# A change to a kernel

A Trainium2 kernel in Tile. Each change is traced through the code before it is run; then its result is given, and at the end why.

## The inputs

From the reference program:

~~~python
D_MODEL = 2048
BATCH = 1
SEQ = 256
DEPTH = 1
MLSTM_WIDTH = D_MODEL // 2
MLSTM_HEADS = 4
MLSTM_V_DIM = MLSTM_WIDTH // MLSTM_HEADS
MLSTM_QK_DIM = MLSTM_V_DIM // 2
MLSTM_CHUNK = 64
CONV_WIDTH = 4
S5_WIDTH = D_MODEL - MLSTM_WIDTH
S5_GROUP = 16
S5_GROUPS = S5_WIDTH // S5_GROUP
S5_STATE = 64
DT_MIN = 1e-3
DT_MAX = 1e-1
D_MIX = MLSTM_WIDTH + S5_WIDTH
QK_COLS = 2 * MLSTM_HEADS * MLSTM_QK_DIM
V_COLS = MLSTM_HEADS * MLSTM_V_DIM
O_COLS = MLSTM_WIDTH
GATE_COLS = MLSTM_HEADS
IN_COLS = QK_COLS + V_COLS + O_COLS + 2 * GATE_COLS + S5_WIDTH
D_FF = ((8 * D_MODEL // 3 + 255) // 256) * 256
EPS = 1e-6
kernel_name = "macaron_mlstm_s5_hybrid"
~~~

The reference program's inputs, by name, type and shape:

~~~text
x: float32 [1, 256, 2048]
ffn1_norm: float32 [1, 2048]
ffn1_w1: float32 [1, 2048, 5632]
ffn1_w3: float32 [1, 2048, 5632]
ffn1_w2: float32 [1, 5632, 2048]
mix_norm: float32 [1, 2048]
w_in: float32 [1, 2048, 4104]
conv_w: float32 [1, 4, 1024]
conv_b: float32 [1, 1024]
b_i: float32 [1, 4]
b_f: float32 [1, 4]
mlstm_norm: float32 [1, 1024]
lam_re: float32 [1, 64, 64]
lam_im: float32 [1, 64, 64]
log_dt: float32 [1, 64]
b_re: float32 [1, 64, 64, 16]
b_im: float32 [1, 64, 64, 16]
c_re: float32 [1, 64, 16, 64]
c_im: float32 [1, 64, 16, 64]
d_skip: float32 [1, 64, 16]
w_glu: float32 [1, 1024, 1024]
b_glu: float32 [1, 1024]
w_out: float32 [1, 2048, 2048]
ffn2_norm: float32 [1, 2048]
ffn2_w1: float32 [1, 2048, 5632]
ffn2_w3: float32 [1, 2048, 5632]
ffn2_w2: float32 [1, 5632, 2048]
final_norm: float32 [2048]
~~~

## The kernel

This version passes the check below. Parts that the changes do not touch are left out, as marked.

~~~python
from contextlib import ExitStack
import concourse.bass as bass
import concourse.tile as tile
from concourse import mybir
from concourse._compat import with_exitstack
from concourse.masks import make_identity
F32 = mybir.dt.float32
F32R = mybir.dt.float32r
AF = mybir.ActivationFunctionType
ALU = mybir.AluOpType
AX = mybir.AxisListType
PSUM = bass.MemoryType.PSUM
DRAM = bass.MemoryType.DRAM
P = 128
S = 256
TT = S // P
D = 2048
DFF = 5632
KD = D // P
NC = 512
KK = 2
FCH = DFF // NC
HALVES = (6, 5)
H = 4
DV = 256
L = 64
NCK = S // L
QK0, V0, O0, U0 = 0, 1024, 2048, 3080
GATE0 = 3072
GW = 36
NPAIR = 32
NJ = 8
HC = S // 2
EPS = 1e-6
S5_RATE = 0.69
AHEAD = 2
WIDE = 1088
WARM = 7
MAGIC = 12582912.0
LOG2E = 1.4426950408889634
LN2_HI, LN2_LO = 0.693359375, -2.12194440054690583e-4
INV2PI = 0.15915494309189535
TWO_PI = 6.283185307179586476925286766559
def _two_pi_parts():
    import math
    parts, rest = [], TWO_PI
    for bits in (8, 8, 8):
        e = math.floor(math.log2(abs(rest)))
        step = 2.0 ** (e - bits + 1)
        part = math.trunc(rest / step) * step
        parts.append(part)
        rest -= part
    parts.append(rest + 2.4492935982947064e-16)
    return parts
class _Layer:
    def __init__(self, ctx, tc, a, out):
        self.ctx, self.tc, self.nc, self.a, self.out = ctx, tc, tc.nc, a, out
        self.hooks = []
        self.bg = []
        self.rate = 1
        self.credit = 0
        self.steps = self.plan()
        self.ahead = []
    def pool(self, name, bufs=1, space=None, ctx=None):
        kw = {"space": space} if space is not None else {}
        if space is None:
            kw["reuse_waits"] = "tile"
        return (ctx or self.ctx).enter_context(self.tc.tile_pool(name=name, bufs=bufs, **kw))
    def after(self, steps, fn):
        self.hooks.append([steps, fn])
    def tick(self):
# ... lines 72 to 83 left out
    def drain_bg(self):
        while self.bg:
            self.bg.pop(0)()
    def bank(self):
        return self.tp.tile([P, 512], F32, name="tpb")
    def pair(self):
        return [self.acc.tile([P, 512], F32, name="accb") for _ in range(TT)]
    def plan(self):
        steps = []
        def add(name, ks, c0, n=NC):
            steps.extend((name, k, KK, c0, n) for k in ks[::KK])
        def ffn(l):
            c0 = 0
            for n in HALVES:
                for c in range(c0, c0 + n):
                    add(f"ffn{l}_w1", range(KD), c * NC)
                    add(f"ffn{l}_w3", range(KD), c * NC)
                for o in range(3 if l == 2 and c0 else 4):
                    add(f"ffn{l}_w2", range(4 * c0, 4 * (c0 + n)), o * NC)
                c0 += n
        ffn(1)
        for c in range(2):
# ... lines 106 to 121 left out
        return steps
    def weights(self, name, k, kk, c0, n):
        while self.steps and len(self.ahead) <= AHEAD:
            step = self.steps.pop(0)
            self.ahead.append((step, self.fetch(*step)))
        step, w = self.ahead.pop(0)
        assert step == (name, k, kk, c0, n), (step, name, k, kk, c0, n)
        return w
    def fetch(self, name, k, kk, c0, n):
        nc = self.nc
        view = self.wview(name)
        raw = self.wraw.tile([P, KK * NC], F32, name="wraw")[:, :kk * n]
        nc.sync.dma_start(out=raw.rearrange("p (k n) -> p k n", n=n), in_=view[:, k:k + kk, c0:c0 + n])
        hi = self.whi.tile([P, KK * NC], F32R, name="whi")[:, :kk * n]
        nc.scalar.copy(hi, raw)
        lo = self.wlo.tile([P, KK * NC], F32R, name="wlo")[:, :kk * n]
        nc.vector.tensor_sub(lo, raw, hi.bitcast(F32))
        return hi.rearrange("p (k n) -> p k n", n=n), lo.rearrange("p (k n) -> p k n", n=n)
    def step_tok(self, acc, xs, part, w, n, first, last):
        nc = self.nc
        wh, wl = w
        todo, late = [], []
        for kk, (k, _) in enumerate(part):
            xh, xl = xs(k)
            for t in range(TT):
# ... lines 147 to 151 left out
        for t, x, wt in todo:
            left.pop(0)
            nc.tensor.matmul(acc[t][:, :n], lhsT=x, rhs=wt, start=first and t not in seen,
                             stop=last and t not in left)
            seen.add(t)
    def gemm_tok(self, acc, xs, view, ks, c0, n, first=True, last=True):
        for i in range(0, len(ks), KK):
            part = ks[i:i + KK]
            w = self.weights(view, part[0][1], len(part), c0, n)
            self.step_tok(acc, xs, part, w, n, first and i == 0, last and i + KK >= len(ks))
            self.tick()
    def start(self, acc, view, gain):
        W = lambda i: self.weights(view, i * KK, KK, 0, NC)
        M = lambda i, w: self.step_tok(acc, self.xs, [(i * KK, 0), (i * KK + 1, 0)], w, NC, i == 0, i == 7)
        T = lambda c, halves=(0, 1): self.transpose_x(c, gain, halves)
        ET = mybir.EngineType
        with self.tc.manual_schedule(engines={ET.PE, ET.Activation, ET.DVE}):
            self.load_x(0, 0, NC // 2)
            T(0, (0,))
            self.ahead.append((self.steps[0], self.fetch(*self.steps.pop(0))))
            self.load_x(0, NC // 2, NC)
            T(0, (1,))
            self.ahead.append((self.steps[0], self.fetch(*self.steps.pop(0))))
            self.load_x(1)
            for i in range(8):
                M(i, W(i))
                if i % 2 == 0 and i < 6:
                    T(i // 2 + 1)
                if i % 2 == 0 and i < 4:
                    self.load_x(i // 2 + 2)
                if i >= 4:
                    self.sumsq(i - 4)
        self.finish_rstd()
    def gemm_ch(self, acc, xs, view, nk, c0):
        nc = self.nc
        for k0 in range(0, nk, KK):
            wh, wl = self.weights(view, k0, KK, c0, NC)
            kw = dict(skip_group_check=True)
            o = lambda nt: acc[nt // 2][:, (nt % 2) * S:(nt % 2 + 1) * S]
            ns = lambda nt: slice(nt * P, (nt + 1) * P)
            for kk in range(KK):
                xh, xl = xs(k0 + kk)
                for nt in range(4):
                    st = k0 + kk == 0 and nt % 2 == 0
                    nc.tensor.matmul(o(nt), lhsT=wh[:, kk, ns(nt)], rhs=xh, start=st, stop=False, **kw)
                    nc.tensor.matmul(o(nt), lhsT=wh[:, kk, ns(nt)], rhs=xl, start=False, stop=False, **kw)
            for kk in range(KK):
                xh, xl = xs(k0 + kk)
                sp = k0 + kk == nk - 1
                for nt in range(4):
                    nc.tensor.matmul(o(nt), lhsT=wl[:, kk, ns(nt)], rhs=xh, start=False, stop=sp, **kw)
            self.tick()
    def wview(self, name):
        return self.a[name][0].rearrange("(k p) n -> p k n", p=P)
    def setup(self):
# ... lines 207 to 211 left out
        self.whi = self.pool("whip", 3)
# ... lines 213 to 215 left out
        self.s5p = self.pool("s5p", 2)
        self.dram = self.ctx.enter_context(self.tc.tile_pool(name="s5dram", bufs=1, space=DRAM))
        self.acc = self.ctx.enter_context(self.tc.tile_pool(name="acc", bufs=4, space=PSUM))
        self.tp = self.ctx.enter_context(self.tc.tile_pool(name="tp", bufs=4, space=PSUM))
        c = self.const
        self.x = [self.xp.tile([P, TT, NC], F32, name=f"x{i}") for i in range(4)]
        xin = self.a["x"][0].rearrange("(t p) n -> p t n", p=P)
        vec0 = self.s5p.tile([KD, P], F32, name="vec0", tag="s5k0")
        nc.sync.dma_start(out=vec0, in_=self.a["ffn1_norm"][0].rearrange("(k p) -> k p", p=P))
        self.load_x = lambda i, a=0, b=NC: nc.sync.dma_start(out=self.x[i][:, :, a:b],
                                                             in_=xin[:, :, i * NC + a:i * NC + b])
        idle = self.junkp.tile([P, NC + 112], F32, name="junk")[:, :NC]
        nc.vector.memset(idle, 0.0)
        self.idle = idle.bitcast(mybir.dt.bfloat16)[:, :NC]
        self.warm(WARM)
        self.ident = c.tile([P, P], F32, name="ident")
        make_identity(nc, self.ident)
        self.ones = c.tile([P, P], F32, name="ones")
        nc.vector.memset(self.ones, 1.0)
        nc.scalar.activation(self.ones[:, 0:1], self.ones[:, 0:1], AF.Square)
        self.mhalf = c.tile([P, 72], F32, name="mhalf")[:, :8]
        nc.vector.memset(self.mhalf, -0.5)
        self.cols0 = c.tile([P, KD], F32, name="cols0")
        b = self.bank()
        nc.tensor.transpose(b[:, :KD], vec0, self.ident[:KD, :KD])
        nc.vector.tensor_copy(self.cols0, b[:, :KD])
        rows = 16 + 16 + 32 + 8 * 4
        vecs = self.s5p.tile([rows, P], F32, name="vecs", tag="s5k0")
# ... lines 244 to 257 left out
        self.cols = c.tile([P, rows], F32, name="cols")
        def late():
            b = self.bank()
            nc.tensor.transpose(b[:, :rows], vecs, self.ident[:rows, :rows])
            nc.vector.tensor_copy(self.cols, b[:, :rows])
            w = where["b_glu"]
            nc.vector.tensor_scalar(self.cols[:, w:w + 8], self.cols[:, w:w + 8], 0.5, None, op0=ALU.mult)
            w = where["mlstm_norm"]
            nc.vector.tensor_scalar(self.cols[:, w:w + 8], self.cols[:, w:w + 8], 0.5, None, op0=ALU.mult)
        self.after(6, late)
        self.col = lambda name, i: self.cols[:, where[name] + i:where[name] + i + 1]
        self.gcol = c.tile([GW, 1], F32, name="gcol")
        nc.vector.memset(self.gcol, 0.0)
        for i, name in enumerate(("b_i", "b_f")):
            nc.gpsimd.dma_start(out=self.gcol[32 * i:32 * i + H, :], in_=self.a[name][0].rearrange("(h o) -> h o", o=1))
        self.wgr = c.tile([P, KD, 2 * H], F32, name="wgr")
    def warm(self, n):
        b = self.bank()
        for i in range(n):
            self.tc.keep_in_program_order(self.nc.tensor.matmul(
                b, lhsT=self.idle[:, :P], rhs=self.idle, start=True, stop=True))
    def new_xT(self):
        self.xh = [None] * 4
        self.xl = [None] * 4
        self.ss = self.small.tile([P, TT, 5], F32, name="ss")
    def square(self, dst, src):
        junk = self.junkp.tile([P, NC], F32, name="junk")[:, :src.shape[-1]]
        return self.nc.scalar.activation(junk, src, AF.Square, accum_out=dst)
    def sumsq(self, c):
        for t in range(TT):
            self.square(self.ss[:, t, c:c + 1], self.x[c][:, t, :])
    def transpose_x(self, c, gain, halves=(0, 1)):
        nc = self.nc
        if halves[0] == 0:
            self.xh[c] = self.xTp.tile([P, 4, S], F32R, name=f"xh{c}")
            self.xl[c] = self.xTp.tile([P, 4, S], F32R, name=f"xl{c}")
        xh, xl = self.xh[c], self.xl[c]
        for half in halves:
            b = self.bank()
            for i in range(2):
                kt = half * 2 + i
                for t in range(TT):
                    o = i * S + t * P
                    nc.tensor.transpose(b[:, o:o + P], self.x[c][:, t, kt * P:(kt + 1) * P], self.ident)
            for i in range(2):
                kt = half * 2 + i
                g = gain(c * 4 + kt)
                src = b[:, i * S:(i + 1) * S]
                nc.scalar.activation(xh[:, kt, :], src, AF.Copy, scale=g)
            for i in range(2):
                kt = half * 2 + i
                g = gain(c * 4 + kt)
                src = b[:, i * S:(i + 1) * S]
                nc.vector.scalar_tensor_tensor(xl[:, kt, :], src, g, xh[:, kt, :].bitcast(F32),
                                               op0=ALU.mult, op1=ALU.subtract)
    def xs(self, k):
        return self.xh[k // 4][:, k % 4, :], self.xl[k // 4][:, k % 4, :]
    def finish_rstd(self):
        nc = self.nc
        tot = self.small.tile([P, TT], F32, name="tot")
        nc.vector.tensor_reduce(tot, self.ss[:, :, 0:4], op=ALU.add, axis=AX.X)
        ms = self.small.tile([P, TT], F32, name="ms")
        nc.vector.tensor_scalar(ms, tot, 1.0 / D, EPS, op0=ALU.mult, op1=ALU.add)
        rstd = self.small.tile([P, TT], F32, name="rstd")
        nc.gpsimd.tensor_tensor(rstd, ms, self.mhalf[:, :TT], op=ALU.pow)
        self.rstd = rstd
    def ffn(self, l, chunk_done):
        nc = self.nc
        w1, w3, w2 = (f"ffn{l}_{n}" for n in ("w1", "w3", "w2"))
        with ExitStack() as ctx:
            gp = self.pool(f"g{l}", HALVES[0], ctx=ctx)
            fp = self.pool(f"f{l}", 2, ctx=ctx)
            self.ffn_ctx(l, ctx)
            c0 = 0
            for hi_, n in enumerate(HALVES):
                gs = []
                self.rate = self.ffn1_rate if l == 1 else 1
                for c in range(n):
                    cc = c0 + c
                    ks = [(k, k) for k in range(KD)]
                    p1 = self.pair()
# ... lines 339 to 343 left out
                    for t in range(TT):
                        s.append(fp.tile([P, NC], F32, name=f"s{t}"))
# ... lines 346 to 351 left out
                    gh = gp.tile([P, 4, S], F32R, name="gh")
                    gl = gp.tile([P, 4, S], F32R, name="gl")
# ... lines 354 to 369 left out
    def tail(self, w2, gs, c0):
        nc = self.nc
        V = nc.vector
# ... lines 373 to 375 left out
        for half in range(2):
            col = c * NC + half * W
            ws = []
            for i, k0 in enumerate(range(0, n, 4)):
                raw = self.wraw.tile([P, KK * NC], F32, name="wraw")
                nc.sync.dma_start(out=raw.rearrange("p (k n) -> p k n", n=W),
                                  in_=self.wview(w2)[:, c0 * 4 + k0:c0 * 4 + k0 + 4, col:col + W])
                if half and i < 4:
                    hi = self.xTp.tile([P, 4, S], F32R, name=f"xh{i}").rearrange("p k n -> p (k n)")
                    lo = self.xTp.tile([P, 4, S], F32R, name=f"xl{i}").rearrange("p k n -> p (k n)")
                else:
                    hi = self.whi.tile([P, KK * NC], F32R, name="whi")
                    lo = self.wlo.tile([P, KK * NC], F32R, name="wlo")
# ... lines 389 to 402 left out
        for t in range(TT):
# ... lines 404 to 408 left out
            tot = self.small.tile([P, 1], F32, name=f"ftot{t}")
            V.tensor_reduce(tot, self.ss[:, t, :], op=ALU.add, axis=AX.X)
            V.tensor_scalar(tot, tot, 1.0 / D, EPS, op0=ALU.mult, op1=ALU.add)
            r = self.small.tile([P, 1], F32, name=f"frstd{t}")
# ... lines 413 to 423 left out
    def tail_mm(self, acc, ts, gs, i, n, w):
        nc = self.nc
        wh, wl = w
        gh, gl = gs[i]
        for kk in range(4):
            st, sp = i == 0 and kk == 0, i * 4 + kk == n - 1
            for t in ts:
                o = acc[t][:, :NC // 2]
                tt = slice(t * P, (t + 1) * P)
                nc.tensor.matmul(o, lhsT=gh[:, kk, tt], rhs=wh[:, kk, :], start=st, stop=False)
                nc.tensor.matmul(o, lhsT=gh[:, kk, tt], rhs=wl[:, kk, :], start=False, stop=False)
                nc.tensor.matmul(o, lhsT=gl[:, kk, tt], rhs=wh[:, kk, :], start=False, stop=sp)
# ... lines 436 to 448 left out
    def ffn_ctx(self, l, ctx):
        if l == 1:
            self.s5_params(ctx)
        else:
            nc = self.nc
            fn = self.pool("fnp", ctx=ctx).tile([P, D], F32, name="fn")
            nc.scalar.dma_start(out=fn, in_=self.a["final_norm"].partition_broadcast(P))
            self.fn = fn
    def s5_params(self, ctx):
# ... lines 458 to 460 left out
        V, G = nc.vector, nc.gpsimd
        n = [0]
        def T(w=NPAIR, dt=F32):
            n[0] += 1
            return sp.tile([P, w], dt, name=f"sp{n[0]}")
        lamrow = sp.tile([NPAIR, 2, P], F32, name="lamrow")
        ldrow = sp.tile([1, 64], F32, name="ldrow")
        braw = [sp.tile([P, NPAIR, 16], F32, name=f"braw{i}") for i in range(2)]
        craw = [sp.tile([P, NJ, 64], F32, name=f"craw{i}") for i in range(2)]
        tasks = self.bg
        def load(**kw):
            tasks.append(lambda: nc.gpsimd.dma_start(**kw))
# ... lines 473 to 485 left out
        maskh = sp.tile([P, 2], F32, name="maskh")
        maskg = sp.tile([P, 2], F32, name="maskg")
        maskq = sp.tile([P, 4], F32, name="maskq")
# ... lines 489 to 521 left out
        s1, s2, em1, sc, t0 = T(dt=I32), T(dt=I32), T(), T(), T()
        def f_dt():
            exp_parts(ld, em1, s1, s2)
            V.scalar_tensor_tensor(dt_, em1, 1.0, s1.bitcast(F32), op0=ALU.add, op1=ALU.mult)
            V.tensor_tensor(dt_, dt_, s2.bitcast(F32), op=ALU.mult)
        tasks.append(f_dt)
        s1b, s2b, em1b = T(dt=I32), T(dt=I32), T()
        def f_ea():
            V.tensor_tensor(ar, lr, dt_, op=ALU.mult)
            exp_parts(ar, em1b, s1b, s2b)
            V.tensor_tensor(sc, s1b.bitcast(F32), s2b.bitcast(F32), op=ALU.mult)
            V.scalar_tensor_tensor(ea, em1b, 1.0, s1b.bitcast(F32), op0=ALU.add, op1=ALU.mult)
            V.tensor_tensor(ea, ea, s2b.bitcast(F32), op=ALU.mult)
            V.tensor_tensor(eam1, em1b, sc, op=ALU.mult)
            V.scalar_tensor_tensor(eam1, sc, -1.0, eam1, op0=ALU.add, op1=ALU.add)
        tasks.append(f_ea)
        NA = 8 * NPAIR
        ang, nn, h2, sh, ch = T(NA), T(NA), T(NA), T(NA), T(NA)
        cosA, sinA, omc = T(NA), T(NA), T()
        av = ang.rearrange("p (m i) -> p m i", m=8)
        def f_ang():
            V.tensor_tensor(av[:, 0, :], li, dt_, op=ALU.mult)
            for m in range(1, 8):
                V.tensor_scalar(av[:, m, :], av[:, 0, :], float(2 ** m), None, op0=ALU.mult)
            V.tensor_scalar(nn, ang, INV2PI, MAGIC, op0=ALU.mult, op1=ALU.add)
            V.tensor_scalar(nn, nn, MAGIC, None, op0=ALU.subtract)
            for part in _two_pi_parts():
                V.scalar_tensor_tensor(ang, nn, -part, ang, op0=ALU.mult, op1=ALU.add)
            V.tensor_scalar(ang, ang, 0.5, None, op0=ALU.mult)
            V.tensor_tensor(h2, ang, ang, op=ALU.mult)
        tasks.append(f_ang)
        def f_sin():
            cs, f = [], 1.0
            for i in range(1, 7):
                f *= -(2 * i) * (2 * i + 1)
                cs.append(1.0 / f)
            cs = cs[::-1]
            V.tensor_scalar(sh, h2, cs[0], None, op0=ALU.mult)
            for cf in cs[1:]:
                V.scalar_tensor_tensor(sh, sh, cf, h2, op0=ALU.add, op1=ALU.mult)
            V.scalar_tensor_tensor(sh, sh, 1.0, ang, op0=ALU.add, op1=ALU.mult)
        tasks.append(f_sin)
        def f_cos():
# ... lines 565 to 570 left out
            for cf in cs[1:]:
                V.scalar_tensor_tensor(ch, ch, cf, h2, op0=ALU.add, op1=ALU.mult)
            V.tensor_scalar(ch, ch, 1.0, None, op0=ALU.add)
            V.scalar_tensor_tensor(sinA, sh, 2.0, ch, op0=ALU.mult, op1=ALU.mult)
            V.scalar_tensor_tensor(nn, sh, 2.0, sh, op0=ALU.mult, op1=ALU.mult)
# ... lines 576 to 581 left out
        self.R = self.const.tile([P, NPAIR], F32, name="R")
        def f_fac():
# ... lines 584 to 590 left out
            V.tensor_tensor(t1, t1, t2, op=ALU.add)
            V.reciprocal(t0, t1)
            V.tensor_tensor(t1, nr, lr, op=ALU.mult)
            V.tensor_tensor(t2, lbi, li, op=ALU.mult)
            V.tensor_tensor(t1, t1, t2, op=ALU.add)
            V.tensor_tensor(fr, t1, t0, op=ALU.mult)
            V.tensor_tensor(t1, lbi, lr, op=ALU.mult)
            V.tensor_tensor(t2, nr, li, op=ALU.mult)
            V.tensor_tensor(t1, t1, t2, op=ALU.subtract)
            V.tensor_tensor(fi, t1, t0, op=ALU.mult)
        tasks.append(f_fac)
        bb = [[sp.tile([P, NPAIR, 16], F32, name=f"bb{ta}{ri}") for ri in range(2)] for ta in range(2)]
        tb = sp.tile([P, NPAIR, 16], F32, name="tb")
        def cmul(dst, x, yr, yi):
            yr_, yi_ = (y.unsqueeze(2).broadcast_to([P, NPAIR, 16]) for y in (yr, yi))
            V.tensor_tensor(dst[0], x[0], yr_, op=ALU.mult)
            V.tensor_tensor(tb, x[1], yi_, op=ALU.mult)
            V.tensor_tensor(dst[0], dst[0], tb, op=ALU.subtract)
            V.tensor_tensor(dst[1], x[0], yi_, op=ALU.mult)
            V.tensor_tensor(tb, x[1], yr_, op=ALU.mult)
            V.tensor_tensor(dst[1], dst[1], tb, op=ALU.add)
        tasks.append(lambda: cmul(bb[1], braw, fr, fi))
        tasks.append(lambda: cmul(bb[0], bb[1], lbr, lbi))
        self.spill = [[self.dram.tile([P, w], F32, name=f"spill{nm}{j}") for nm, w in
                       (("rot", 1024), ("w1", 512), ("w2", 512), ("k0", 128))] for j in range(NJ)]
        def per_j(j):
# ... lines 617 to 619 left out
            tr = [st.tile([P, 4, 64], F32, name=f"tr{i}") for i in range(2)]
            def table(lo, hi):
                if lo == 0:
                    G.memset(rv[:, 0, :, 0:1], 1.0)
                    G.memset(rv[:, 1, :, 0:1], 0.0)
                for l in range(lo, hi):
                    k = 1 << l
                    pc, ps = (v[:, l + 1, ii].unsqueeze(2).broadcast_to([P, 4, k]) for v in (cv, sv))
                    for a, (u0, u1, op) in enumerate(((pc, ps, ALU.subtract), (ps, pc, ALU.add))):
                        G.tensor_tensor(tr[0][:, :, :k], rv[:, 0, :, 0:k], u0, op=ALU.mult)
                        G.tensor_tensor(tr[1][:, :, :k], rv[:, 1, :, 0:k], u1, op=ALU.mult)
                        G.tensor_tensor(rv[:, a, :, k:2 * k], tr[0][:, :, :k], tr[1][:, :, :k], op=op)
            stg = [st.tile([P, 4, 2, 2, 16], F32, name=f"stg{ri}") for ri in range(2)]
            def stage_b():
                mh = maskh.unsqueeze(1).unsqueeze(3).broadcast_to([P, 4, 2, 16])
                for ri in range(2):
                    for ta in range(2):
                        src = bb[ta][ri][:, ii, :].unsqueeze(2).broadcast_to([P, 4, 2, 16])
                        V.tensor_tensor(stg[ri][:, :, ta], src, mh, op=ALU.mult)
            stc = [st.tile([P, 2, 64], F32, name=f"stc{ri}") for ri in range(2)]
            def stage_c():
                for ri in range(2):
                    src = craw[ri][:, j, :].unsqueeze(1).broadcast_to([P, 2, 64])
                    self.tc.keep_in_program_order(V.tensor_tensor(
                        stc[ri], src, maskg.unsqueeze(2).broadcast_to([P, 2, 64]), op=ALU.mult))
            def trans():
                b = self.bank()
                for ri in range(2):
                    sv_ = stg[ri].rearrange("p (m d) t g h -> p m (d t g h)", d=2)
                    for m in range(2):
                        o = (ri * 2 + m) * P
                        nc.tensor.transpose(b[:, o:o + P], sv_[:, m, :], self.ident)
                nc.scalar.copy(w1, b)
                b2 = self.bank()
                for ri in range(2):
                    nc.tensor.transpose(b2[:, ri * P:(ri + 1) * P], stc[ri].rearrange("p g q -> p (g q)"), self.ident)
                nc.scalar.copy(w2[:, 0:128], b2[:, 0:128])
                nc.scalar.activation(w2[:, 128:256], b2[:, 128:256], AF.Copy, scale=-1.0)
            tw = [st.tile([P, 4, 32], F32, name=f"tw{i}") for i in range(2)]
            def clam():
                w = w2.rearrange("p (a q r) -> p a q r", a=4, q=4)
                lr_, li_ = (v[:, ii].unsqueeze(2).broadcast_to([P, 4, 32]) for v in (lbr, lbi))
                V.tensor_tensor(tw[0], w[:, 0], lr_, op=ALU.mult)
                V.tensor_tensor(tw[1], w[:, 1], li_, op=ALU.mult)
                V.tensor_tensor(w[:, 2], tw[0], tw[1], op=ALU.add)
                V.tensor_tensor(tw[0], w[:, 1], lr_, op=ALU.mult)
                V.tensor_tensor(tw[1], w[:, 0], li_, op=ALU.mult)
                V.tensor_tensor(w[:, 3], tw[0], tw[1], op=ALU.subtract)
            def kzero():
                b = self.bank()
                for q in range(4):
                    qs = slice(q * 32, (q + 1) * 32)
                    for ri in range(2):
                        nc.tensor.matmul(b[qs, 0:32], lhsT=stg[ri][:, q, 1].rearrange("p g h -> p (g h)"),
                                         rhs=w2[:, ri * P + q * 32:ri * P + (q + 1) * 32],
                                         start=(ri == 0), stop=(ri == 1), tile_position=(0, q * 32))
                V.tensor_tensor(k0.rearrange("p (q r) -> p q r", q=4),
                                b[:, 0:32].unsqueeze(1).broadcast_to([P, 4, 32]),
                                maskq.unsqueeze(2).broadcast_to([P, 4, 32]), op=ALU.mult)
            def spill():
                for t, d in zip((rot, w1, w2, k0), self.spill[j]):
                    nc.gpsimd.dma_start(out=d, in_=t)
# ... lines 682 to 687 left out
    def s5_tiles(self, skip=None):
        return [self.s5p.tile([P, w], F32, name=f"s5{nm}") if i != skip else None for i, (nm, w) in
                enumerate((("rot", 1024), ("w1", 512), ("w2", 512), ("k0", 128)))]
    def mixer(self, chunk_done):
        nc = self.nc
        V, G, A = nc.vector, nc.gpsimd, nc.scalar
        self.drain_bg()
        self.rate = 1
        with ExitStack() as ctx:
            ma = self.pool("mixa", ctx=ctx)
            mp = self.pool("mix", ctx=ctx)
            tp2 = self.pool("mix2", 2, ctx=ctx)
            win, wglu, wout = "w_in", "w_glu", "w_out"
            ks = [(k, k) for k in range(KD)]
            rstd = lambda t: self.rstd[:, t:t + 1]
            rB = mp.tile([P, S], F32, name="rB")
            hrstd = mp.tile([P, TT], F32, name="hrstd")
            def make_rB():
                b = self.bank()
                for t in range(TT):
                    dg = tp2.tile([P, S], F32, name="dg", tag="th")[:, :P]
                    V.tensor_scalar(dg, self.ident, rstd(t), None, op0=ALU.mult)
                    nc.tensor.matmul(b[:, t * P:(t + 1) * P], lhsT=self.ones, rhs=dg, start=True, stop=True)
                V.tensor_copy(rB, b[:, :S])
                V.tensor_scalar(hrstd, self.rstd, 0.5, None, op0=ALU.mult)
            self.after(7, make_rB)
            uT = [ma.tile([P, 4, 2, HC], F32, name=f"uT{i}", tag=f"uT{i}") for i in range(2)]
            u4 = [ma.tile([P, 8, HC], F32, name=f"u4{i}", tag=f"u4{i}") for i in range(2)]
            def evac_u(hf, acc):
                for b in range(2):
                    V.tensor_tensor(uT[hf][:, 2 * b:2 * b + 2].rearrange("p j t c -> p j c t"),
                                    acc[b].rearrange("p (j c t) -> p j c t", j=2, t=2),
                                    rB.rearrange("p (c t) -> p c t", t=2).unsqueeze(1).broadcast_to([P, 2, HC, 2]),
                                    op=ALU.mult)
                v4 = u4[hf].rearrange("p (j e) c -> p j e c", e=2)
                for q in range(4):
                    for ta in range(2):
                        r = (q % 2) * 64 + ta * 32
                        nc.gpsimd.dma_start(out=v4[r:r + 32, :, q // 2, :],
                                            in_=uT[hf][q * 32:(q + 1) * 32, :, ta, :])
            yT = ma.tile([P, NJ, S], F32, name="yT")
            yh = ma.tile([P, NJ, S], F32R, name="yh")
            yl = ma.tile([P, NJ, S], F32R, name="yl")
            Ss = [mp.tile([P, 4, HC + 1], F32, name=f"S{i}") for i in range(2)]
            for i in range(2):
                G.memset(Ss[i][:, :, 0:1], 0.0)
            Rt = [mp.tile([P, 4, HC], F32, name=f"Rt{i}") for i in range(2)]
            for i in range(2):
                G.memset(Rt[i][:, :, 0:1], 0.0)
            w1x = [mp.tile([P, 4, 2, P], F32, name=f"w1x{i}") for i in range(2)]
            for i in range(2):
                G.memset(w1x[i], 0.0)
            def s5(j):
                hf, jj = j // 4, j % 4
                env = {}
                def load():
                    rot, _, w2, k0 = self.s5_tiles(1)
                    for t, d in zip((rot, w2, k0), (self.spill[j][0],) + tuple(self.spill[j][2:])):
                        nc.sync.dma_start(out=t, in_=d)
                    w1 = w1x[j % 2]
                    for d in range(2):
                        nc.sync.dma_start(out=w1[d * 64:(d + 1) * 64, :, d, :], in_=self.spill[j][1]
                                          [d * 64:(d + 1) * 64, :].rearrange("p (r c) -> p r c", c=P))
                    rv = rot.rearrange("p (a q c) -> p a q c", a=2, q=4)
                    At = [mp.tile([P, 4, HC], F32, name=f"A{i}") for i in range(4)]
                    A.copy(Rt[j % 2][:, :, 1:],
                           self.R[:, 4 * j:4 * j + 4].unsqueeze(2).broadcast_to([P, 4, HC - 1]))
                    env["t"] = rv, w1, w2, k0, At
                def drive():
                    rv, w1, w2, k0, At = env["t"]
                    X = []
                    for ri in range(2):
                        b = self.bank()
                        for q in range(4):
                            nc.tensor.matmul(b[:, q * P:(q + 1) * P], lhsT=w1[:, ri * 2 + q // 2, q % 2, :],
                                             rhs=u4[hf][:, 2 * jj + q // 2, :], start=True, stop=True)
                        X.append(b.rearrange("p (q c) -> p q c", q=4))
                    cs, sn = rv[:, 0], rv[:, 1]
                    V.tensor_tensor(At[0], X[0], cs, op=ALU.mult)
                    V.tensor_tensor(At[3], X[0], sn, op=ALU.mult)
                    V.tensor_tensor(At[1], X[1], sn, op=ALU.mult)
                    V.tensor_tensor(At[2], X[1], cs, op=ALU.mult)
                    G.tensor_tensor(At[0], At[0], At[1], op=ALU.add)
                    G.tensor_tensor(At[2], At[2], At[3], op=ALU.subtract)
                def scan():
                    rv, w1, w2, k0, At = env["t"]
                    for a in (0, 2):
                        x = At[a].rearrange("p q c -> p (q c)")
                        V.tensor_tensor_scan(x, Rt[j % 2].rearrange("p q c -> p (q c)"), x, 0.0,
                                             op0=ALU.mult, op1=ALU.add)
                def unrotate():
                    rv, w1, w2, k0, At = env["t"]
                    cs, sn = rv[:, 0], rv[:, 1]
                    zr, zi, Bt = At[0], At[2], (At[1], At[3])
                    G.tensor_tensor(Bt[0], zr, cs, op=ALU.mult)
                    G.tensor_tensor(Bt[1], zi, sn, op=ALU.mult)
                    G.tensor_tensor(Ss[0][:, :, 1:], Bt[0], Bt[1], op=ALU.subtract)
                    G.tensor_tensor(Bt[0], zi, cs, op=ALU.mult)
                    G.tensor_tensor(Bt[1], zr, sn, op=ALU.mult)
                    G.tensor_tensor(Ss[1][:, :, 1:], Bt[0], Bt[1], op=ALU.add)
                def emit():
                    rv, w1, w2, k0, At = env["t"]
                    b = self.bank()
                    kw = dict(skip_group_check=True)
                    nc.tensor.matmul(b[:, 0:HC], lhsT=k0, rhs=uT[hf][:, jj, 0, :], start=True, stop=False, **kw)
                    for ta in range(2):
                        for ri in range(2):
                            for q in range(4):
                                qs = slice(q * 32, (q + 1) * 32)
                                o = ((1 - ta) * 2 + ri) * P + q * 32
                                nc.tensor.matmul(b[qs, ta * HC:(ta + 1) * HC], lhsT=w2[:, o:o + 32],
                                                 rhs=Ss[ri][:, q, ta:ta + HC], start=False, stop=(ri == 1),
                                                 tile_position=(0, q * 32), **kw)
                    V.scalar_tensor_tensor(yT[:, j, :], uT[hf][:, jj].rearrange("p t c -> p (t c)"),
                                           self.col("d_skip", j), b[:, :S], op0=ALU.mult, op1=ALU.add)
                def act():
                    A.activation(yT[:, j, :], yT[:, j, :], AF.Gelu_apprx_tanh)
                    A.copy(yh[:, j, :], yT[:, j, :])
                    V.tensor_sub(yl[:, j, :], yT[:, j, :], yh[:, j, :].bitcast(F32))
                return [load, drive, scan, unrotate, emit, act]
# ... lines 808 to 812 left out
            def u_chunk(hf):
                acc = self.pair()
                self.gemm_ch(acc, self.xs, win, KD, U0 + hf * NC)
                evac_u(hf, acc)
            self.rate = 0
            u_chunk(0)
            wg = mp.tile([P, 2, KD, GW], F32R, name="wg", tag="qkc")
            G.memset(wg.bitcast(F32), 0.0)
            for g in range(2):
                A.copy(wg[:, 0, :, 32 * g:32 * g + H], self.wgr[:, :, g * H:(g + 1) * H])
            for g in range(2):
                V.tensor_sub(wg[:, 1, :, 32 * g:32 * g + H], self.wgr[:, :, g * H:(g + 1) * H],
                             wg[:, 0, :, 32 * g:32 * g + H].bitcast(F32))
            gbank = self.bank()
            for k in range(KD):
                xh, xl = self.xs(k)
                for i, (w, x) in enumerate(((0, xh), (0, xl), (1, xh))):
                    nc.tensor.matmul(gbank[0:GW, 0:S], lhsT=wg[:, w, k, :], rhs=x, start=(k == 0 and i == 0),
                                     stop=(k == KD - 1 and i == 2))
            Dm = mp.tile([P, H, 384], F32, name="Dm")
            em = mp.tile([P, TT, H], F32, name="em")
            for i, part in zip((1, 8, 12), self.gates(ma, mp, gbank, rB, Dm, em)):
                self.after(i, part)
            self.rate = S5_RATE
            u_chunk(1)
            oth = mp.tile([P, TT, 1024], F32, name="oth")
            for c in range(2):
                acc = self.pair()
                self.gemm_tok(acc, self.xs, win, ks, O0 + c * NC, NC)
                for t in range(TT):
                    dst = oth[:, t, c * NC:(c + 1) * NC]
                    A.activation(dst, acc[t], AF.Tanh, scale=hrstd[:, t:t + 1])
                    G.tensor_scalar(dst, dst, 1.0, None, op0=ALU.add)
            qkc = mp.tile([P, 8, S], F32, name="qkc", tag="qkc")
            qkp = [None] * 2
            def conv(hf, i):
                j = hf * 4 + i
                src = qkp[hf][:, i, :]
                o = qkc[:, j, :]
                V.tensor_scalar(o, src[:, 3:3 + S], self.col("conv_w", 24 + j), self.col("conv_b", j),
                                op0=ALU.mult, op1=ALU.add)
                for w in range(3):
                    V.scalar_tensor_tensor(o, src[:, w:w + S], self.col("conv_w", w * 8 + j), o,
                                           op0=ALU.mult, op1=ALU.add)
                A.activation(o, o, AF.Silu)
            def scores(h):
                b = self.bank()
                q, k = qkc[:, h, :], qkc[:, 4 + h, :]
                nc.tensor.matmul(b[:, 0:S], lhsT=k[:, 0:P], rhs=q, start=True, stop=True)
                nc.tensor.matmul(b[:, S:S + P], lhsT=k[:, P:S], rhs=q[:, P:S], start=True, stop=True)
                V.scalar_tensor_tensor(Dm[:, h, :], b[:, :384], float(P) ** -0.5, Dm[:, h, :],
                                       op0=ALU.mult, op1=ALU.mult)
            for hf in range(2):
                acc = self.pair()
                self.gemm_ch(acc, self.xs, win, KD, QK0 + hf * NC)
                qkp[hf] = ma.tile([P, WIDE], F32, name=f"qkp{hf}", tag=f"qkp{hf}")[:, :4 * (S + 3)].rearrange("p (j s) -> p j s", j=4)
                G.memset(qkp[hf][:, :, 0:3], 0.0)
                for b in range(2):
                    V.tensor_tensor(qkp[hf][:, 2 * b:2 * b + 2, 3:], acc[b].rearrange("p (j s) -> p j s", j=2),
                                    rB.unsqueeze(1).broadcast_to([P, 2, S]), op=ALU.mult)
                for i in range(4):
                    self.after(1 + 2 * i, lambda hf=hf, i=i: conv(hf, i))
            vx = []
            hm, hmh, hml = [None], [None] * 2, [None] * 2
            def heads(c):
                banks = [[self.bank() for t in range(TT)] for h in range(2)]
                ss = tp2.tile([P, TT, 2], F32, name="hss")
                den = tp2.tile([P, TT, 2], F32, name="den")
                for h in range(2):
                    hh = 2 * c + h
                    for t in range(TT):
                        o = banks[h][t][:, :DV + 1]
                        nc.tensor.matmul(o, lhsT=Dm[:, hh, t * P:(t + 1) * P], rhs=vx[c][:, 0, h, :],
                                         start=True, stop=(t == 0))
                        if t == 1:
                            nc.tensor.matmul(o, lhsT=Dm[:, hh, S:S + P], rhs=vx[c][:, 1, h, :],
                                             start=False, stop=True)
                        junk = self.junkp.tile([P, NC], F32, name="junk")
                        A.activation(junk[:, :DV], o[:, :DV], AF.Square, accum_out=ss[:, t, h:h + 1])
                        V.tensor_copy(den[:, t, h:h + 1], o[:, DV:])
                V.scalar_tensor_tensor(den, den, -1.0, den, op0=ALU.mult, op1=ALU.max)
                V.tensor_tensor(den, den, em[:, :, 2 * c:2 * c + 2], op=ALU.max)
                V.reciprocal(den, den)
                V.tensor_tensor(ss, ss, den, op=ALU.mult)
                V.tensor_tensor(ss, ss, den, op=ALU.mult)
                V.tensor_scalar(ss, ss, 1.0 / DV, EPS, op0=ALU.mult, op1=ALU.add)
                G.tensor_tensor(ss, ss, self.mhalf[:, 0:4].rearrange("p (t h) -> p t h", t=2), op=ALU.pow)
                V.tensor_tensor(den, den, ss, op=ALU.mult)
                if c == 0:
                    hm[0] = mp.tile([P, TT, H, DV], F32, name="hm", tag="qkc")
                for h in range(2):
                    hh = 2 * c + h
                    for t in range(TT):
                        V.scalar_tensor_tensor(hm[0][:, t, hh, :], banks[h][t][:, :DV], den[:, t, h:h + 1],
                                               oth[:, t, hh * DV:(hh + 1) * DV], op0=ALU.mult, op1=ALU.mult)
            def heads_T(c):
                hmh[c] = ma.tile([P, 4, S], F32R, name=f"hmh{c}", tag=f"qkp{c}")
                hml[c] = ma.tile([P, 4, S], F32R, name=f"hml{c}", tag=f"vx{c}")
                for half in range(2):
                    b = self.bank()
                    hh = 2 * c + half
                    for i in range(2):
                        for t in range(TT):
                            o = i * S + t * P
                            nc.tensor.transpose(b[:, o:o + P], hm[0][:, t, hh, i * P:(i + 1) * P], self.ident)
                    for i in range(2):
                        kt = half * 2 + i
                        g = self.col("mlstm_norm", c * 4 + kt)
                        src = b[:, i * S:(i + 1) * S]
                        A.activation(hmh[c][:, kt, :], src, AF.Copy, scale=g)
                        V.scalar_tensor_tensor(hml[c][:, kt, :], src, g, hmh[c][:, kt, :].bitcast(F32),
                                               op0=ALU.mult, op1=ALU.subtract)
            for c in range(2):
                v = ma.tile([P, WIDE], F32, name=f"vx{c}", tag=f"vx{c}")[:, :4 * (DV + 1)].rearrange("p (t h d) -> p t h d", t=TT, h=2)
                G.memset(v[:, :, :, DV:], 1.0)
                vx.append(v)
                acc = self.pair()
                self.gemm_tok(acc, self.xs, win, ks, V0 + c * NC, NC)
                for t in range(TT):
                    A.activation(v[:, t, :, 0:DV], acc[t].rearrange("p (h d) -> p h d", h=2), AF.Copy, scale=rstd(t))
                if c == 0:
                    for h in range(H):
                        scores(h)
                    self.after(1, lambda: heads(0))
                    self.after(4, lambda: heads_T(0))
                else:
                    self.after(1, lambda: heads(1))
                    self.after(4, lambda: heads_T(1))
            hx = lambda k: (hmh[k // 4][:, k % 4, :], hml[k // 4][:, k % 4, :])
            def add_x(c, acc):
                for t in range(TT):
                    xt = self.x[c][:, t, :]
                    V.tensor_tensor(xt, acc[t], xt, op=ALU.add)
            a0, a1 = self.pair(), self.pair()
            lo, hi = [(k, k) for k in range(4)], [(k, k) for k in range(4, 8)]
            self.gemm_tok(a0, hx, wout, lo, 0, NC, last=False)
            self.gemm_tok(a1, hx, wout, lo, NC, NC, last=False)
            self.gemm_tok(a0, hx, wout, hi, 0, NC, first=False)
            add_x(0, a0)
            self.gemm_tok(a1, hx, wout, hi, NC, NC, first=False)
# ... lines 953 to 958 left out
            hsh = [ma.tile([P, 4, S], F32R, name=f"hsh{i}", tag=f"uT{i}") for i in range(2)]
            hsl = [ma.tile([P, 4, S], F32R, name=f"hsl{i}", tag=f"u4{i}") for i in range(2)]
            def evac_glu(hf, acc):
                for i in range(4):
                    j = hf * 4 + i
                    th = tp2.tile([P, S], F32, name="th")
                    A.activation(th, acc[i // 2][:, (i % 2) * S:(i % 2 + 1) * S], AF.Tanh, scale=0.5,
                                 bias=self.col("b_glu", j))
                    hs = tp2.tile([P, S], F32, name="hs")
# ... lines 968 to 983 left out
    def gates(self, ma, mp, gbank, rB, Dm, em):
        nc = self.nc
        V, G, A = nc.vector, nc.gpsimd, nc.scalar
        raw = ma.tile([GW, 4, S], F32, name="g_rows", tag="vx1")
        rows = raw[0:H]
        more = ma.tile([H, 4, S], F32, name="g_more", tag="qkp1")
        E = ma.tile([H, NCK, S], F32, name="g_E", tag="vx0")
        li, f, bc, M = (rows[:, i, :] for i in range(4))
        e, rmask = more[:, 0, :], more[:, 1, :]
        oneh = more[:, 2:4, :].rearrange("p a (b c) -> p (a b) c", c=P)
        E0 = li
        mr = e
        zero = mp.tile([H, L], F32, name="g_zero")
        mp_ = mp.tile([H, NCK + 1], F32, name="g_mp")
        ec = mp.tile([P, 8, H], F32, name="g_ec")
        def rows_part():
            V.tensor_tensor(raw[:, 0, :], gbank[0:GW, 0:S], rB[0:GW, :], op=ALU.mult)
            V.tensor_scalar(raw[:, 0, :], raw[:, 0, :], self.gcol, None, op0=ALU.add)
            V.tensor_copy(f, raw[32:32 + H, 0, :])
            V.memset(rmask, 1.0)
# ... lines 1004 to 1007 left out
            A.activation(e, e, AF.Ln, bias=self.ones[0:H, 0:1])
            V.scalar_tensor_tensor(f, f, 0.0, e, op0=ALU.min, op1=ALU.subtract)
            V.tensor_tensor_scan(bc, rmask, f, 0.0, op0=ALU.mult, op1=ALU.add)
            V.tensor_tensor(E0, li, bc, op=ALU.subtract)
            V.memset(mp_, 0.0)
            for c in range(NCK):
                s = slice(c * L, (c + 1) * L)
                e1 = slice(c * L + L - 1, c * L + L)
                V.tensor_tensor_scan(M[:, s], zero, E0[:, s], mp_[:, c:c + 1], op0=ALU.add, op1=ALU.max)
                V.tensor_tensor(mp_[:, c + 1:c + 2], M[:, e1], bc[:, e1], op=ALU.add)
            for c in range(NCK):
                if c:
                    V.tensor_scalar(E[:, c, 0:c * L], E[:, c - 1, 0:c * L], bc[:, c * L - 1:c * L], None, op0=ALU.add)
                    V.tensor_copy(E[:, c, c * L:], E0[:, c * L:])
                else:
                    V.tensor_copy(E[:, c, :], E0)
            V.tensor_tensor(mr, bc, M, op=ALU.add)
            V.tensor_scalar(oneh, self.ident[0:H, 0:H].unsqueeze(2).broadcast_to([H, H, P]), -1.0, None, op0=ALU.mult)
        def columns_part():
            b = self.bank()
            src = [E[:, c, 0:P] for c in range(NCK)] + [E[:, c, P:S] for c in (2, 3)] + [mr[:, 0:P], mr[:, P:S]]
            for i, s in enumerate(src):
                nc.tensor.transpose(b[:, i * H:(i + 1) * H], s, self.ident[0:H, 0:H])
            V.tensor_copy(ec, b[:, 0:8 * H].rearrange("p (i h) -> p i h", h=H))
            A.activation(em, ec[:, 6:8, :], AF.Exp, scale=-1.0)
        def matrix_part():
            for h2 in range(2):
                b = self.bank()
                for hh in range(2):
                    h = h2 * 2 + hh
                    mb = b[:, hh * S:(hh + 1) * S]
                    nc.tensor.matmul(mb, lhsT=oneh[:, h, :], rhs=M, start=True, stop=True)
                    for c in range(NCK):
                        V.tensor_scalar(Dm[:, h, c * L:(c + 1) * L], mb[:, c * L:(c + 1) * L], ec[:, c, h:h + 1], 0.0,
                                        op0=ALU.add, op1=ALU.min)
                    for c in (2, 3):
                        V.tensor_scalar(Dm[:, h, S + (c - 2) * L:S + (c - 1) * L], mb[:, c * L:(c + 1) * L],
                                        ec[:, 2 + c, h:h + 1], 0.0, op0=ALU.add, op1=ALU.min)
                    A.activation(Dm[:, h, :], Dm[:, h, :], AF.Exp)
            for o in (0, S):
                v = Dm[:, :, o:o + P]
                G.affine_select(out=v, in_=v, pattern=[[0, H], [1, P]], compare_op=ALU.is_ge, fill=0.0,
                                base=0, channel_multiplier=-1)
        return [rows_part, columns_part, matrix_part]
    def run(self):
        nc = self.nc
        self.setup()
        self.new_xT()
        def then(gain):
            def done(c):
                if c == 0:
                    self.new_xT()
                self.sumsq(c)
                if c == 3:
                    self.finish_rstd()
                    self.after(2, lambda: self.transpose_x(c, gain))
                else:
                    self.after(1, lambda: self.transpose_x(c, gain))
            return done
        self.ffn(1, then(lambda k: self.col("mix_norm", k)))
        self.mixer(then(lambda k: self.col("ffn2_norm", k)))
        xf = []
        def done(c):
            if c == 0:
                self.new_xT()
            self.sumsq(c)
            for t in range(TT):
                nc.gpsimd.tensor_tensor(self.x[c][:, t, :], self.x[c][:, t, :], self.fn[:, c * NC:(c + 1) * NC],
                                        op=ALU.mult)
        self.ffn(2, done)
@with_exitstack
def layer_kernel(ctx: ExitStack, tc: tile.TileContext, a: dict, out: bass.AP):
    ET = mybir.EngineType
    with tc.manual_schedule(engines={ET.SP}):
        _Layer(ctx, tc, a, out).run()
_INS = ["x", "ffn1_norm", "ffn1_w1", "ffn1_w3", "ffn1_w2", "mix_norm", "w_in", "conv_w", "conv_b", "b_i", "b_f",
        "mlstm_norm", "lam_re", "lam_im", "log_dt", "b_re", "b_im", "c_re", "c_im", "d_skip", "w_glu", "b_glu",
        "w_out", "ffn2_norm", "ffn2_w1", "ffn2_w3", "ffn2_w2", "final_norm"]
_OUT = (1, S, D)
def kernel(**inputs):
# ... lines 1088 to 1094 left out
    for name in _INS:
        v = _np.ascontiguousarray(inputs[name])
        arrays[f"in_{name}_dram"] = v
        args[name] = nc.dram_tensor(f"in_{name}_dram", v.shape, _mybir.dt.from_np(v.dtype), kind="ExternalInput").ap()
    out = nc.dram_tensor("out_0_dram", _OUT, F32, kind="ExternalOutput").ap()
# ... lines 1100 to 1104 left out
~~~

## The check

Each version is built for the chip and then run in the instruction-level simulator with its race detector on. The run must end, and the outputs must be finite and agree with the reference within bounds. A version can fail by a data race, a semaphore race, a deadlock, NaN or inf, wrong values, a read of memory that it has not written, or a refusal by the build. The simulator fills memory that was never written with NaN and refuses most reads of bytes that still belong to an earlier tile. Tile gives a tile its slot at its first write; tiles of one tag take their slots in the order in which the code first writes them, while other ready work may be reordered; a deadlock over slots is found when the kernel is built.

## Change 1, to the kernel above

~~~diff
--- before.py
+++ after.py
@@ -35,7 +35,8 @@
 S5_RATE = 0.69
 AHEAD = 2
 WIDE = 1088
-WARM = 7
+WARM = 8
+MORE_WARM = 4
 MAGIC = 12582912.0
 LOG2E = 1.4426950408889634
 LN2_HI, LN2_LO = 0.693359375, -2.12194440054690583e-4
@@ -166,11 +167,11 @@
         T = lambda c, halves=(0, 1): self.transpose_x(c, gain, halves)
         ET = mybir.EngineType
         with self.tc.manual_schedule(engines={ET.PE, ET.Activation, ET.DVE}):
-            self.load_x(0, 0, NC // 2)
+            self.load_x(0)
             T(0, (0,))
             self.ahead.append((self.steps[0], self.fetch(*self.steps.pop(0))))
-            self.load_x(0, NC // 2, NC)
             T(0, (1,))
+            self.warm(MORE_WARM)
             self.ahead.append((self.steps[0], self.fetch(*self.steps.pop(0))))
             self.load_x(1)
             for i in range(8):
@@ -750,8 +751,8 @@
                                           [d * 64:(d + 1) * 64, :].rearrange("p (r c) -> p r c", c=P))
                     rv = rot.rearrange("p (a q c) -> p a q c", a=2, q=4)
                     At = [mp.tile([P, 4, HC], F32, name=f"A{i}") for i in range(4)]
-                    A.copy(Rt[j % 2][:, :, 1:],
-                           self.R[:, 4 * j:4 * j + 4].unsqueeze(2).broadcast_to([P, 4, HC - 1]))
+                    self.tc.keep_in_program_order(A.copy(
+                        Rt[j % 2][:, :, 1:], self.R[:, 4 * j:4 * j + 4].unsqueeze(2).broadcast_to([P, 4, HC - 1])))
                     env["t"] = rv, w1, w2, k0, At
                 def drive():
                     rv, w1, w2, k0, At = env["t"]
@@ -898,8 +899,7 @@
                 V.tensor_scalar(ss, ss, 1.0 / DV, EPS, op0=ALU.mult, op1=ALU.add)
                 G.tensor_tensor(ss, ss, self.mhalf[:, 0:4].rearrange("p (t h) -> p t h", t=2), op=ALU.pow)
                 V.tensor_tensor(den, den, ss, op=ALU.mult)
-                if c == 0:
-                    hm[0] = mp.tile([P, TT, H, DV], F32, name="hm", tag="qkc")
+                hm[0] = oth.rearrange("p t (h d) -> p t h d", h=H)
                 for h in range(2):
                     hh = 2 * c + h
                     for t in range(TT):
@@ -931,10 +931,10 @@
                 for t in range(TT):
                     A.activation(v[:, t, :, 0:DV], acc[t].rearrange("p (h d) -> p h d", h=2), AF.Copy, scale=rstd(t))
                 if c == 0:
-                    for h in range(H):
-                        scores(h)
-                    self.after(1, lambda: heads(0))
-                    self.after(4, lambda: heads_T(0))
+                    for h, n in enumerate((1, 2, 5, 6)):
+                        self.after(n, lambda h=h: scores(h))
+                    self.after(4, lambda: heads(0))
+                    self.after(7, lambda: heads_T(0))
                 else:
                     self.after(1, lambda: heads(1))
                     self.after(4, lambda: heads_T(1))
@@ -1034,15 +1034,17 @@
             for h2 in range(2):
                 b = self.bank()
                 for hh in range(2):
+                    nc.tensor.matmul(b[:, hh * S:(hh + 1) * S], lhsT=oneh[:, h2 * 2 + hh, :], rhs=M,
+                                     start=True, stop=True)
+                for hh in range(2):
                     h = h2 * 2 + hh
                     mb = b[:, hh * S:(hh + 1) * S]
-                    nc.tensor.matmul(mb, lhsT=oneh[:, h, :], rhs=M, start=True, stop=True)
-                    for c in range(NCK):
-                        V.tensor_scalar(Dm[:, h, c * L:(c + 1) * L], mb[:, c * L:(c + 1) * L], ec[:, c, h:h + 1], 0.0,
-                                        op0=ALU.add, op1=ALU.min)
-                    for c in (2, 3):
-                        V.tensor_scalar(Dm[:, h, S + (c - 2) * L:S + (c - 1) * L], mb[:, c * L:(c + 1) * L],
-                                        ec[:, 2 + c, h:h + 1], 0.0, op0=ALU.add, op1=ALU.min)
+                    for o, c0, n in ((0, 0, NCK), (S, NCK, NCK // 2)):
+                        t0 = S - n * L
+                        V.tensor_tensor(Dm[:, h, o:o + n * L].rearrange("p (c t) -> p c t", c=n),
+                                        mb[:, t0:].rearrange("p (c t) -> p c t", c=n),
+                                        ec[:, c0:c0 + n, h:h + 1].broadcast_to([P, n, L]), op=ALU.add)
+                    V.tensor_scalar(Dm[:, h, :], Dm[:, h, :], 0.0, None, op0=ALU.min)
                     A.activation(Dm[:, h, :], Dm[:, h, :], AF.Exp)
             for o in (0, S):
                 v = Dm[:, :, o:o + P]
~~~

### Trace

**Step 1, the hunks in order.**
(a) `WARM` 7 → 8, new `MORE_WARM = 4`: the count of idle matmuls into one `tp` bank.
(b) `start`: `x0` is loaded by one DMA instead of two; `self.warm(MORE_WARM)` is added inside the manual schedule. Touches the tag `tpb` (4 slots) and the tile behind `self.idle` (tag `junk`).
(c) `s5.load`: the ACT copy into `Rt[j % 2]` is wrapped in `keep_in_program_order`.
(d) `heads`: `hm[0]` becomes a view of `oth`; the tile of tag `qkc` is gone.
(e) V loop, c == 0: `scores` moves to hooks 1, 2, 5, 6; `heads(0)` goes from 1 to 4, `heads_T(0)` from 4 to 7.
(f) `matrix_part`: both matmuls of a bank come first; six `tensor_scalar` per head become two `tensor_tensor` and one `tensor_scalar`.

**Step 2, x load.** `load_x = lambda i, a=0, b=NC` makes `load_x(0)` cover columns 0:512 of both row tiles. T(0,(0,)) reads kt 0 and 1, columns 0:256; T(0,(1,)) reads kt 2 and 3, columns 256:512. Every byte has its writer before its reader in code order. The removed second DMA was the only writer of 256:512, and the enlarged one covers it.

**Step 3, warm.** Could the extra warm read `idle` after its slot has passed to another `junk` tile? The printed users of `junk` are `square` and `heads`. In `start`, `square` is first reached through `self.sumsq(i - 4)` at i = 4, after the warm in code. The release of the idle tile depends on all its accessors, the four new matmuls included, so the next `junk` tile waits for them. The depth of `junkp` is in lines left out, but a single slot gives the same order.

Does that wait close a cycle? PE runs in code order here: four transposes for half 0, four for half 1, four warm matmuls, then M(0). None of the warm matmuls needs anything that comes later. The first `square` sits behind M(4) in code, on ACT, and waits only backwards.

Banks: warm in `setup`, the `cols0` transpose, T half 0, T half 1, warm again. The fifth `tpb` tile needs the first one back, whose only accessors are the eight setup matmuls. Each of those has `start=True` over all 512 columns, so nothing old is accumulated, and nobody reads the result. Operands: `idle` is zeroed as 512 fp32, and its bf16 view `[:, :NC]` covers the first 1024 of 2048 bytes; the output is 512 fp32 columns, one bank, within the one-bank limit of the Trainium skill's PSUM page. How the builder treats `keep_in_program_order` inside `manual_schedule` is not printed; both request code order, so no contradiction shows.

**Step 4, the Rt copy.** Does holding this copy in order make ACT wait on something behind it? For j = 0 and 1 the copy needs `self.R` (finished by `drain_bg` in code) and no earlier scan. For j = 2 it overwrites `Rt[0]`, last read by scan(0), whose code must precede it: the copy already wrote the same buffer with the same hazard. For j = 7 it waits on scan(5). The scheduling of these lists is in lines left out, but the wrap adds edges only from code-earlier to code-later, data edges point the same way, and the copy writes `Rt[j % 2]`, whose slot no other tile of its tag takes, so among these no loop appears. Column 0 is still written by `G.memset(Rt[i][:, :, 0:1], 0.0)`.

**Step 5, hm over oth.** Shape: `oth` is [128, 2, 1024], split with h = 4 into d = 256, so `hm[0][:, t, hh, :]` is `oth[:, t, hh*256:(hh+1)*256]`. The final operation reads exactly that slice as in1 and writes it: an element-for-element overwrite with PSUM as the one other tensor. The Trainium skill's VectorE page warns of partial overlap in the two-port modes; this overlap is exact, and an operation with a PSUM source and two tensors has no such mode.

Does heads(0) destroy gates that heads(1) needs? heads(0) writes hh 0 and 1, columns 0:512; heads(1) reads 512:1024. `heads_T(0)` reads hh 0 and 1 and `heads_T(1)` reads hh 2 and 3, each after its own `heads`. A missing `if c == 0` only rebinds the same view. `qkc` now keeps its slot for longer, which the later score hooks require: no `hm` tile claims the slot while scores 2 and 3 are outstanding.

**Step 6, hook times.** `tick` is partly left out; from `after`, counts are taken as ticks. The gemm for V c = 1 has 16 / 2 = 8 ticks.
- 1: scores(0). 2: scores(1). 4: heads(0), reading Dm 0 and 1. 5: scores(2). 6: scores(3). 7: heads_T(0).

Then `heads(1)` comes one tick into the out projection, tick 9, after scores 2 and 3. Are all conv outputs there by scores(0)? Scores(0) needs qkc 0 and 4; the last conv hook (hf = 1, i = 3, at 7) fires in the eight ticks of V c = 0. Yes.

Is `hmh[0]` bound before `hx(0)`? The first `gemm_tok(a0, hx, ...)` follows all eight ticks, and heads_T(0) fired at the seventh. `hmh[1]` is bound at tick 4 of the out projection: a0 lo takes 1 and 2, a1 lo takes 3 and 4, and `hi` comes next. This has one tick of slack at position 7 and none at `hmh[1]`, which is unchanged.

Slots: `hml[0]` takes `vx0`, whose last reader is heads(0) at tick 4; `hmh[0]` takes `qkp0`, last read by conv. heads(0) fills four `tpb` banks; scores(2) needs one back. Their readers are the square, the copy of `den` and the products into `hm`, none of which depends on scores(2).

**Step 7, matrix_part.** Bank b gets head h2*2 in 0:256 and the next in 256:512, both `start=True`. The Trainium skill's PSUM page says such a start clears the bank's bits, not its data, and neither group adds again, so the first half survives. All reads now follow both matmuls.

Columns for h = 0: trip 1, o = 0, c0 = 0, n = 4, t0 = 0: mb[:, 0:256] as [4, 64], ec[:, 0:4], out Dm 0:256. Trip 2, o = 256, c0 = 4, n = 2, t0 = 256 − 128 = 128: mb[:, 128:256], ec[:, 4:6], out Dm 256:384. The old code used ec 2 + c for c = 2, 3, namely 4 and 5, on the same columns. h = 3 has the same offsets inside mb = b[:, 256:512]. The minimum with 0 then covers all 384 columns before Exp, so the positive exponents are still cut.

Legality: one PSUM input and one SBUF input with step 0 in its last dimension, three dimensions, all from partition 0. `ec` 0..5 are written by the `tensor_copy` of `columns_part` at hook 8, before hook 12.

**Step 8, weighing.** No fault was found. The riskiest new access is the overwrite of `oth` as `hm`, closed by `oth[:, t, hh * DV:(hh + 1) * DV]` naming the same slice as the output. Next come the late score hooks, closed by `heads(1)` being registered after the eight ticks. What remains uncertain is the omitted `tick` and the builder's handling of the ordering wrap. The forecast is a pass.

Verdict before the run: it passes the check (chance of passing: 88 in 100).

### Result

The version passed the check. It also gave the right result on a Trainium2 chip.

## Why change 1 passed

A near version deadlocked:

~~~text
DeadlockException: Deadlock detected!
Tile hm_8538 (needed by I-8539, InstTensorScalarPtr from kernel.py::907) is waiting for a slot of tag 'qkc' of pool 'mix' (bufs=1); all of that tag's slots are held by qkc_7549.
Tile tpb_8561 (needed by I-8562, InstMatmult from kernel.py::862) is waiting for a slot of tag 'tpb' (without tag= or offset=, a tile's tag is its name) of pool 'tp' (bufs=4); all of that tag's slots are held by tpb_8506, tpb_8507, tpb_8508, tpb_8509.
[cut]
~~~

From that version to this one:

~~~diff
--- before.py
+++ after.py
@@ -900,6 +900,5 @@
                 G.tensor_tensor(ss, ss, self.mhalf[:, 0:4].rearrange("p (t h) -> p t h", t=2), op=ALU.pow)
                 V.tensor_tensor(den, den, ss, op=ALU.mult)
-                if c == 0:
-                    hm[0] = mp.tile([P, TT, H, DV], F32, name="hm", tag="qkc")
+                hm[0] = oth.rearrange("p t (h d) -> p t h d", h=H)
                 for h in range(2):
                     hh = 2 * c + h
~~~

The change delays `scores(2)` and `scores(3)` to hooks 5 and 6 but runs `heads(0)` at hook 4. So `qkc` still has readers to come when `hm` is first written. The line that keeps this right is `hm[0] = oth.rearrange("p t (h d) -> p t h d", h=H)`: `hm` needs no slot.

The near version kept `hm[0] = mp.tile([P, TT, H, DV], F32, name="hm", tag="qkc")`. Its message says `hm_8538` waits for the one slot of tag `qkc`, held by `qkc_7549`, and `tpb_8561`, needed by a matmul, waits for one of four banks. The code closes the loop. `heads(0)` takes four banks, and the last reader of each is the product into `hm`. The next score matmul needs a bank back, and `qkc` cannot be released before the scores have read it. That the matmul belongs to `scores(2)` follows from the hook order.

In the kernel before the change, all four `scores(h)` stood before `heads(0)`, so the `qkc` tag could be shared. The rule, slots given at first write in code order, is the checker's; the loop is the code's.

The overwrite of `oth` is exact: product and in1 name the same 256 columns, and `heads(1)` reads only columns 512:1024. The chip run gave the right result.

The trace in hindsight. Steps 5 and 6 decided it: no `hm` tile claims the `qkc` slot while scores 2 and 3 are outstanding, and the four banks of `heads(0)` have no reader that depends on `scores(2)`. The ticks recount to 16 / 2 = 8, the last conv hook to 1 + 2·3 = 7, and the bank order in step 3 to five `tpb` tiles. Step 8 ranked the `oth` overwrite above the slot cycle, which the near version shows to be the sharper risk. Steps 3, 4 and 6 rested on left-out lines: the depth of `junkp`, the placing of the `s5` hooks, and `tick`. The pass settles, for this build, the ordering wrap inside the manual schedule.

To carry over. When readers of a single-slot tile are moved behind a step that first writes another tile of that tag, check whether that step holds the PSUM banks those readers need. Writing into a buffer that already holds its slot removes the slot edge; the values stay right only if each write destroys nothing that a later step still reads, which holds here because each product overwrites exactly the elements it reads.
